# A change to a kernel

A Trainium2 kernel in raw Bass. Each change is traced through the code before it is run; then its result is given, and at the end why.

## The inputs

From the reference program:

~~~python
D_MODEL = 1024
BATCH = 1
SEQ = 256
DEPTH = 2
MOBA_HEADS = 8
HEAD_DIM = 64
MOBA_BLOCK = 256
MOBA_TOPK = 3
MOBA_Q_CHUNK = 16
MLA_HEADS = 8
MLA_Q_LORA = 384
MLA_KV_LORA = 256
MLA_NOPE = 64
MLA_ROPE = 32
MLA_V = 64
ROPE_THETA = 10000.0
DIFF_HEADS = 4
DIFF_QK = 64
DIFF_V = 2 * DIFF_QK
PLE_DIM = 256
Q_BLOCK = 128
NORM_EPS = 1e-5
NEG = -1e30
MOBA_W = MOBA_HEADS * HEAD_DIM
MLA_W = MLA_HEADS * MLA_V
DIFF_W = DIFF_HEADS * DIFF_V
DIFF_QK_W = DIFF_HEADS * 2 * DIFF_QK
IN_SIZES = (MOBA_W, MOBA_W, MOBA_W, MOBA_W,
            MLA_Q_LORA, MLA_KV_LORA, MLA_ROPE, MLA_W,
            DIFF_QK_W, DIFF_QK_W, DIFF_W, DIFF_W)
IN_WIDTH = sum(IN_SIZES)
N_BRANCH = 3
ALPHA = (2 * DEPTH) ** 0.25
BETA = (8 * DEPTH) ** -0.25
D_MIX = D_MODEL
GROUP_DIM = 64
W_A = D_MIX // 4
W_SSD = D_MIX // 2
W_CONF = D_MIX - W_A - W_SSD
A_CONV = 3
SSD_HEAD_DIM = 64
SSD_HEADS = W_SSD // SSD_HEAD_DIM
SSD_GROUPS = 2
SSD_STATE = 128
SSD_CONV = 4
SSD_CHUNK = 128
CONF_KERNEL = 31
def setup_inputs(seed=0):
    out = dict(first_inputs(seed))
    for name, value in second_inputs(seed + 1).items():
        if name != "x":
            out[name + "_2"] = value
    return out
def setup_inputs(seed=0):
    import zlib
    import numpy as np
    out = dict(_drawn_inputs(seed))
    spreads = {}
    factors = {'mla_q_norm_g': 8.0,
     'mla_kv_norm_g': 8.0,
     'diff_lambda': 2.862,
     'diff_subln_g': 8.0,
     'b_merge': 8.0,
     'conf_ln_g_2': 4.339,
     'conf_ln_b_2': 5.741,
     'norm_final_2': 8.107,
     'conv_ssd_b_2': 3.349,
     'ssd_norm_w_2': 3.432,
     'norm_ffn_2': 2.703}
    for name, (base, spread) in spreads.items():
        noise = np.random.default_rng([zlib.crc32(name.encode()), seed]).standard_normal(out[name].shape)
        drawn = base * np.exp(spread * noise) if base else spread * noise
        out[name] = __import__('jax').numpy.asarray(drawn.astype(out[name].dtype))
    for name, factor in factors.items():
        out[name] = (out[name] * factor).astype(out[name].dtype)
    return out
~~~

## The kernel

This version passes the check below. Parts that the changes do not touch are left out, as marked.

~~~python
from contextlib import ExitStack
import numpy as np
import concourse.bass as bass
from concourse import mybir
F32 = mybir.dt.float32
ACT = mybir.ActivationFunctionType
ALU = mybir.AluOpType
AX = mybir.AxisListType
P = 128
S = 256
TT = S // P
D = 1024
DT = D // P
LAYERS = 2
HEADS = 8
HD = 64
ROPE = 32
MLA_D = HD + ROPE
# ... lines 19 to 26 left out
RING = 3
# ... lines 28 to 31 left out
BANKS = 4
# ... lines 33 to 40 left out
C_IDENT, C_DIST, C_MASK, C_TRI, C_MASKT, C_ROT, C_COS, C_SIN, C_LAM, C_DESC, C_IOTA, C_END = (
# ... lines 42 to 81 left out
    def __init__(self, handle, per=0):
        self.h, self.per = handle, per
    def at(self, turn, n):
        return turn * self.per + n
class Groups:
# ... lines 87 to 92 left out
    def index(self, name):
        return self.names.index(name)
    def nth(self, g):
        return sum(o == self.owner[g] for o in self.owner[:g + 1])
    def count(self, owner):
        return sum(o == owner for o in self.owner)
    def wait_full(self, eng, turn, name):
        eng.wait_ge(self.full.h, self.full.at(turn, self.index(name) + 1))
        return self.index(name) % self.banks
    def wait_drained(self, eng, turn, name):
        g = self.index(name)
        s = self.drained[self.owner[g]]
        eng.wait_ge(s.h, s.at(turn, self.nth(g)))
    def wait_bank(self, eng, turn, name):
        g = self.index(name)
        if g >= self.banks:
            self.wait_drained(eng, turn, self.names[g - self.banks])
# ... lines 110 to 138 stand in the diff
    + [("w_out", c, 256, 8) for c in range(0, 1024, 256)]
    + [("w_pg", c, 256, 8) for c in range(0, 1024, 256)])
assert len(UNITS1) % RING == 0
SPLIT1 = ([f"{h}{x}{n}" for h in "ad" for x in "qkv" for n in range(2)] + ["mc0", "mc1"]
# ... lines 143 to 146 left out
SPLIT_AT = [u for u, kind in enumerate(KINDS1) if kind == "split"]
# ... lines 148 to 157 left out
def build_kernel(nc, a, out):
    ctx = ExitStack()
    with ctx:
        def sb(name, shape, stack=ctx):
            return stack.enter_context(nc.sbuf_tensor(name, shape, F32))
        def sb_r(name, shape, stack=ctx):
            return stack.enter_context(nc.sbuf_tensor(name, shape, mybir.dt.float32r))
        def sem(name):
            return ctx.enter_context(nc.semaphore(name))
        def signal(name, per=0):
            return Signal(sem(name), per)
        bank = [ctx.enter_context(nc.psum_tensor(f"bank{i}", [P, 512], F32)) for i in range(8)]
# ... lines 170 to 175 left out
        cst = sb("cst", [P, C_END])
        xT = sb("xT", [P, DT, S])
        m0 = ExitStack()
        xh = sb_r("x_high", [P, DT, S], m0)
# ... lines 180 to 186 stand in the diff
        m1 = ExitStack()
        aqk = sb("aqk", [P, 8, S], m1)
        dqk = sb("dqk", [P, 8, S], m1)
# ... lines 190 to 196 stand in the diff
        mv = sb("mv", [P, TT, 512], m1)
        rot = sb("rot", [P, 2, 512], m1)
        zs = sb("zs", [P, 12, S], m1)
        gates = sb("gates", [P, 8, S], m1)
        xl = sb_r("x_low", [P, DT, S], m1)
# ... lines 202 to 208 stand in the diff
        psum_ = sb("sums", [P, 8], m1)
        pinv = sb("pinv", [P, 8], m1)
        lam_p = sb("lam_p", [P, 2, HD], m1)
# ... lines 212 to 219 stand in the diff
        cat = sb("cat", [P, DT, S], m2)
        rs2 = sb("rs2", [P, 4, S], m2)
# ... lines 222 to 267 left out
        landed = [signal(f"w_landed{i}", 16 * len(UNITS1) // RING) for i in range(RING)]
# ... lines 269 to 272 left out
        hi_done, lo_done = (signal(n, 2 * len(SPLIT1)) for n in ("w_high_done", "w_low_done"))
        used = signal("split_half_used", len(SPLIT1))
# ... lines 275 to 283 stand in the diff
        par_in = signal("params_landed", 16)
        full = signal("group_full", sum(n not in STEPS for n, _ in ORDER1))
        dr_a = signal("drained_by_scalar", sum(o == "a" for _, o in ORDER1))
        dr_v = signal("drained_by_vector", sum(o == "v" for _, o in ORDER1))
        G1 = Groups([x for x in ORDER1 if x[0] not in STEPS], full, dr_a, dr_v)
# ... lines 289 to 292 left out
        z_tanh = signal("z_tanh", 6)
        ms_std, ms_done = (signal(n, 1) for n in ("latent_std", "latent_normed"))
        dn_sq, dn_std = (signal(n, 1) for n in ("diff_squares", "diff_std"))
# ... lines 296 to 300 left out
        mgd = signal("merged", 8)
        r_ready = signal("r_ready", 4)
        r2_ready = signal("r_gated", 4)
# ... lines 304 to 310 stand in the diff
            return (u + RING) % RING_E
        def expert_unit(u, cols, k):
            return ring_e[:, slot_e(u), 0:k * cols].rearrange("p (k n) -> p k n", n=cols)
        def views(b, n=2):
            return bank[b][:, :].rearrange("p (t s) -> p t s", t=n)
# ... lines 316 to 334 left out
        split_at2 = [u for u, kind in enumerate(kinds2) if kind == "split"]
# ... lines 336 to 351 left out
        out_full, out_done = signal("out_rows_ready"), sem("out_written")
        full2 = signal("group2_full", len(ORDER2))
        d2a = signal("drained2_by_scalar", sum(o == "a" for _, o in ORDER2))
        d2v = signal("drained2_by_vector", sum(o == "v" for _, o in ORDER2))
        G2 = Groups(ORDER2, full2, d2a, d2v, BANKS2)
        rt_full = signal("router_full")
        over_ready = signal("over_list_ready")
        def unit_used(eng, turn, m, s=0):
# ... lines 360 to 378 stand in the diff
                sp.dma_start(unit_view(u % RING, unit[3], unit[4]), source(*unit)).then_inc(
                    landed[u % RING].h, 16)
            def load(turn, e, m, name, half, step, s=0):
                rows = a[name][0]
                if name == "moe_w_down_2":
                    dram = rows[bass.ds(e, 1), bass.ds(step * 512 + half * S, S), :]
                    view = expert_unit(m, 1024, 2)
                else:
                    dram = rows[bass.ds(e, 1), half * 512:half * 512 + 512, bass.ds(step * 512, 512)]
# ... lines 388 to 433 left out
        sq_ready, std_ready = signal("norm_squares", 4), signal("norm_std", 1)
# ... lines 435 to 440 left out
        cf_sq, cf_std, cf_half, cf_t, cf_done = (signal(n, 1) for n in (
            "conf_squares", "conf_std", "conf_scaled", "conf_tanh", "conf_done"))
        yz_r, yz_sq, yz_std, yn_done, ac_done = (signal(n, k) for n, k in (
            ("yz_ready", 1), ("yz_squares", 1), ("yz_std", 1), ("yn_done", 1), ("branch_a_done", 1)))
        x_up = signal("x_updated")
        pad0, eps_set = sem("pads_cleared"), sem("eps_set")
# ... lines 447 to 460 left out
        nrm = {n: signal("norm_x_" + n) for n in ("sq", "full", "log", "std", "h")}
        fin_full = signal("result_full")
        @block.tensor
        def _(pe):
# ... lines 465 to 481 left out
            def split_project_first(b, slot, lo_at, x, count, wait_high, wait_low):
# ... lines 483 to 491 left out
                for kk in range(DT):
                    if kk % 2 == 0:
                        wait_low(kk // 2)
                    for t in range(2):
                        ins = mm(views(b)[:, t, :], wh[:, kk, t * P:(t + 1) * P], x[1][:, kk, :], False,
                                 kk == DT - 1, share=True)
                        if kk == DT - 1:
                            ins.then_inc((used if t == 0 else count).h, 1)
            def split_values(b, slot, lo_at, x, count):
                wh, wl = (w[:, slot, :].rearrange("p (k n) -> p k n", n=S) for w in (whi, wlo))
                pe.wait_ge(lo_done.h, lo_at + 1)
                for t in range(TT):
                    rows = slice(t * P, (t + 1) * P)
                    for kk in range(DT):
                        mm(views(b)[:, t, :], x[0][:, kk, rows], wh[:, kk, :], kk == 0, False)
# ... lines 507 to 519 stand in the diff
            def layer_body(layer):
# ... lines 521 to 527 left out
                def take(cols, k):
                    u = turn_to("plain")
                    s = landed[u % RING]
                    pe.wait_ge(s.h, s.at(layer, 16 * (u // RING + 1)))
                    return unit_view(u % RING, cols, k)
                def take_split(name):
                    turn_to("split")
                    q = splits[0]
                    splits[0] += 1
# ... lines 537 to 542 stand in the diff
                    for t in range(2):
# ... lines 544 to 608 left out
                for name, who in ORDER1:
# ... lines 610 to 634 left out
                    elif name == "pt":
                        w = take(256, 2)
                        b = begin(name)
                        for kk in range(2):
# ... lines 639 to 647 stand in the diff
                        if j == 0:
                            w = take(1024, 2)
                            G1.wait_drained(pe, layer, "pt")
                        project(name, w[:, :, 256 * j:256 * j + 256], peT, 2)
# ... lines 652 to 655 left out
                    elif name[:1] == "r":
                        if name == "rk":
                            G1.wait_drained(pe, layer, "mc2")
                            src, width = kr[0:MLA_D, :], S
# ... lines 660 to 704 left out
                    elif name in ("lm", "lv"):
                        b = begin(name)
                        owed[0] = w_free if name == "lm" else None
                        src, ready = (merged, r2_ready) if name == "lm" else (sq, ln_sq)
                        for kk in range(DT):
                            if kk % 2 == 0:
                                pe.wait_ge(ready.h, ready.at(layer, kk // 2 + 1))
                            ins = mm(views(b)[:, 0, :], ONES[D], src[:, kk, :], kk == 0, kk == DT - 1)
# ... lines 713 to 723 stand in the diff
                return w_free if u and kinds2[u - 1] == "plain" else None
# ... lines 725 to 730 left out
            def take(cols, k):
                u = turn_to("plain")
                unit_wait(pe, first_units + u)
# ... lines 734 to 1069 left out
        def _(act):
            def fn(dst, src, func, **kw):
                return nc.scalar.activation(dst, src, func, **kw)
            def copy(dst, src, scale=1.0):
                return nc.scalar.activation(dst, src, ACT.Copy, scale=scale)
            def split(slot, landed_at, q_slot, free, halves=(0, 1)):
                act.wait_ge(landed[slot].h, landed_at)
                for t in halves:
# ... lines 1078 to 1102 stand in the diff
                        fn(sc[:, m, 0:S], sc[:, m, 0:S], ACT.Exp, bias=nmax[:, m:m + 1],
                           accum_out=psum_[:, m:m + 1])
                        ins = fn(sc[:, m, S:384], sc[:, m, S:384], ACT.Exp, bias=nmax[:, 4 + m:5 + m],
# ... lines 1106 to 1114 left out
                def take_y(n):
                    kind, b = BATCHES[n]
                    act.wait_ge(pv_full.h, pv_full.at(layer, n + 1))
                    t0 = {"moba": 0, "mla": 4, "diff": 8}[kind] + 2 * b
# ... lines 1119 to 1131 stand in the diff
                    b = G1.wait_full(act, layer, f"mg{j}")
                    if j >= 4:
                        G1.wait_drained(act, layer, f"b{'abc'[j // 4 - 1]}{j % 4}")
                    for t in range(2):
                        ins = fn(gates[:, 2 * (j % 4) + t, :], views(b)[:, t, :], ACT.Tanh, scale=0.5,
                                 bias=par2[:, 2 * j + t:2 * j + t + 1])
                    ins.then_inc(dr_a.h, 1)
# ... lines 1139 to 1213 stand in the diff
                take_turned(5)
# ... lines 1215 to 1217 left out
                after("mg3")
# ... lines 1219 to 1231 stand in the diff
                        act.wait_ge(centred.h, centred.at(layer, j + 1))
# ... lines 1233 to 1245 stand in the diff
            def split2(i, free, times=0, halves=(0, 1)):
                n = first_units + split_at2[i]
                split(n % RING, times + 16 * (n // RING + 1), i % 2, free, halves)
            def high2(m, name, halves=(0, 1)):
                i = m * (len(SPLIT2) + 2 * FD) + SPLIT2.index(name)
                before = SPLIT2[SPLIT2.index(name) - 2]
                def free(t):
                    if t == 0:
                        act.wait_ge(used.h, first_splits + i - 1)
# ... lines 1255 to 1257 left out
            def high_ffn(g, halves=(0, 1)):
                def free(t):
                    if g >= 2 and t == 0:
                        act.wait_ge(used.h, first_splits + len(SPLIT2) + g - 1)
                    elif g >= 2:
                        act.wait_ge(ff_full.h, g - 1)
                    elif t == 0:
                        act.wait_ge(used.h, first_splits + len(SPLIT2) + g - 1)
                    else:
                        G2.wait_full(act, 0, SPLIT2[len(SPLIT2) + g - 2])
                split2(len(SPLIT2) + g, free, halves=halves)
            def high_parts(k):
# ... lines 1270 to 1283 stand in the diff
                    elif j == 0:
# ... lines 1285 to 1291 stand in the diff
                fn(ta[:, 0], views(b), ACT.Tanh, scale=0.5).then_inc(d2a.h, 1)
                high2(m, "xb1")
                act.wait_ge(pad0, 3)
                def pad(j):
                    b = G2.wait_full(act, m, f"xb{j}")
                    copy(xp[:, 2 * j:2 * j + 2, SSD_TAPS - 1:], views(b)).then_inc(d2a.h, 1)
                def tanh_x(j):
                    act.wait_ge(xc_half.h, xc_half.at(m, j + 1))
                    fn(xth[:, 2 * j:2 * j + 2, :], xc[:, 2 * j:2 * j + 2, :], ACT.Tanh).then_inc(xc_t.h, 1)
# ... lines 1301 to 1339 left out
                def exps(j):
                    G2.wait_drained(act, m, f"acb{j}")
                    fn(em[:, 2 * j:2 * j + 2, :], em[:, 2 * j:2 * j + 2, :], ACT.Exp, scale=-1.0).then_inc(em_exp.h, 1)
# ... lines 1343 to 1348 left out
                tanh_z(1)
# ... lines 1350 to 1360 stand in the diff
                for j in range(4):
                    if n < 3:
                        G2.wait_drained(act, n - 1, f"wo{j}")
                    square(j).then_inc(nrm["sq"].h, 1)
# ... lines 1365 to 1371 stand in the diff
            high_ffn(1)
            def gate(step, half, b):
                act.wait_ge(ff_full.h, step)
                fn(ta[:, half], views(b), ACT.Tanh, scale=0.5).then_inc(ff_t.h, 1)
# ... lines 1376 to 1475 left out
        def _(dve):
            link_at = [0, 0]
            def tt_(dst, x, z, op):
                return nc.vector.tensor_tensor(dst, x, z, op)
            def ts(dst, x, s1, s2=None, op0=ALU.mult, op1=None):
                if op1 is None:
                    return nc.vector.tensor_scalar(dst, x, s1, None, op0)
                return nc.vector.tensor_scalar(dst, x, s1, s2, op0, op1)
# ... lines 1484 to 1486 left out
            def link(ins):
                link_at[0] += 1
# ... lines 1489 to 1495 stand in the diff
                def softmax(n):
# ... lines 1497 to 1523 left out
                def silu2(name, i, k):
                    b = G1.wait_full(dve, layer, name)
                    dve.wait_ge(z_tanh.h, z_tanh.at(layer, k + 1))
                    stt(zs[:, 2 * k:2 * k + 2, :], tmp[:, i, :].rearrange("p (t s) -> p t s", t=2), 1.0,
                        views(b), ALU.add, ALU.mult).then_inc(dr_v.h, 1)
# ... lines 1529 to 1545 left out
                ts(par2[:, 0:24], par[:, P_BM:P_BM + 24], 0.5).then_inc(halfb.h, 1)
                ts(par2[:, 24:25], par[:, P_SUB:P_SUB + 1], par[:, P_LAM + 1:P_LAM + 2])
                lv = par[:, P_LQK:P1_END].rearrange("p (a b d) -> p a b d", b=2, d=HD)
# ... lines 1549 to 1552 left out
                link(tt_(lam[:, 2:3], lam[:, 3:4], par[:, P_LAM:P_LAM + 1], ALU.subtract))
                softmax(0)
                drain("dk0", dqk[:, 4:6, :])
# ... lines 1556 to 1569 stand in the diff
                    n = 1 if name == "rk" else 2
                    r = slice(HD, MLA_D)
# ... lines 1572 to 1575 left out
                    tt_(turned, got, table(C_SIN), ALU.mult).then_inc(dr_v.h, 1)
# ... lines 1577 to 1579 left out
                rope("rk", kr[HD:MLA_D, :].unsqueeze(1), 0).then_inc(kroped.h, 1)
                for j in range(4):
                    rope(f"rq{j}", qb[HD:MLA_D, 2 * j:2 * j + 2, :], j + 1).then_inc(rope_q.h, 1)
# ... lines 1583 to 1589 stand in the diff
                gate(0)
                softmax(4)
                silu2("bz0", 0, 2)
                silu2("bz1", 1, 3)
# ... lines 1594 to 1604 stand in the diff
                dve.wait_ge(y_ready.h, y_ready.at(layer, 6))
                gate(1)
                for c, br in enumerate("abc"):
                    for j in range(4):
# ... lines 1609 to 1611 left out
                        dst = merged[:, 2 * j:2 * j + 2, :]
                        if c == 0:
                            stt(dst, g, 1.0, views(b), ALU.add, ALU.mult).then_inc(dr_v.h, 1)
# ... lines 1615 to 1625 left out
                for j in range(4):
# ... lines 1627 to 1629 left out
                    stt(merged[:, 2 * j:2 * j + 2, :], u, 0.5, r1[:, 2 * j:2 * j + 2, :], ALU.mult, ALU.add).then_inc(
                        r2_ready.h, 1)
                b = G1.wait_full(dve, layer, "lm")
                for j in range(4):
# ... lines 1634 to 1651 stand in the diff
                tt_(hl[:, pair, :], h[:, pair, :], hh[:, pair, :].bitcast(F32), ALU.subtract).then_inc(
                    hl_ready.h, 1)
            def low2(i, t):
                n = first_units + split_at2[i]
                dve.wait_ge(hi_done.h, 2 * (first_splits + i) + t + 1)
                tt_(half_of(wlo[:, i % 2, :], t), half_of(ring[:, n % RING, :], t),
                    half_of(whi[:, i % 2, :], t).bitcast(F32), ALU.subtract).then_inc(lo_done.h, 1)
            def mixer(m):
                def drain(name):
                    return G2.wait_full(dve, m, name)
                def low(name, halves=(0, 1)):
                    for t in halves:
                        low2(m * (len(SPLIT2) + 2 * FD) + SPLIT2.index(name), t)
# ... lines 1665 to 1879 left out
            def low(turn, m, s=0):
                dve.wait_ge(eh_done.h, turn * UNITS_E + s * 6 + (m + 1))
                tt_(ewl[:, m % SPLITS_E, :], ring_e[:, slot_e(m), :], ewh[:, m % SPLITS_E, :].bitcast(F32),
                    ALU.subtract).then_inc(el_done.h, 1)
# ... lines 1884 to 2030 left out
            for n in range(4):
                dve.wait_ge(fin_full.h, n + 1)
# ... lines 2033 to 2039 stand in the diff
            nc.gpsimd.memset(ones[:, 3], 1.0 / P).then_inc(ones_set, 1)
            nc.gpsimd.memset(zeros[:, 0:256], 0.0).then_inc(w_free.h, RING)
            nc.gpsimd.memset(kr[0:HD, :], 0.0).then_inc(ones_set, 1)
            nc.gpsimd.memset(zeros[:, 256:512], 0.0).then_inc(ones_set, 1)
            def low(slot, q_slot, hi_at):
                for t in range(2):
                    pool.wait_ge(hi_done.h, hi_at + t)
# ... lines 2047 to 2061 stand in the diff
            for m in range(LAYERS):
                if m == 0:
                    pool.wait_ge(x_ready.h, b1_end)
# ... lines 2065 to 2116 left out
~~~

## The check

Each version is built for the chip and then run in the instruction-level simulator with its race detector on. The run must end, and the outputs must be finite and agree with the reference within bounds. A version can fail by a data race, a semaphore race, a deadlock, NaN or inf, wrong values, a read of memory that it has not written, or a refusal by the build. The simulator fills memory that was never written with NaN and refuses most reads of bytes that still belong to an earlier tile. The race detector takes semaphore waits and drains, with what follows from them, as order. Queue order serves between TensorE's matmuls and transposes, except in the row-tile case below; on another engine it does not order a compute instruction's write after an earlier compute instruction's read, whatever the distance. It also counts as data races, when nothing orders them, two engines on one PSUM bank and 32-partition quadrant, reads included; two matmuls from different row tiles of one tiling mode into one bank and quadrant; and two Pool instructions in which different Q7 cores both read or both write the same 16 partitions, the cores being counted from each operand's start partition. A wait on an engine's compute instruction covers its earlier compute instructions. Most reads of SBUF or PSUM bytes last written under another tensor's name are refused, padding included.

## Change 1, to the kernel above

~~~diff
--- before.py
+++ after.py
@@ -110,29 +110,30 @@
         return g % self.banks
 BATCHES = [("moba", 0), ("moba", 1), ("diff", 0), ("diff", 1), ("mla", 0), ("mla", 1)]
 ORDER1 = [
+    ("pt", "a"), ("pl0", "a"), ("pl1", "a"), ("pl2", "a"), ("pl3", "a"),
     ("aq0", "a"), ("aq1", "a"), ("ak0", "v"), ("ak1", "v"), ("av0", "a"), ("av1", "a"), ("A", 0),
-    ("dq0", "a"), ("dq1", "a"), ("B", 0), ("dk0", "v"), ("dk1", "v"), ("V", 0), ("A", 1),
-    ("dv0", "a"), ("dv1", "a"), ("B", 1), ("mc0", "a"), ("mc1", "a"), ("V", 1), ("A", 2),
-    ("mc2", "a"), ("pt", "a"), ("pl0", "a"), ("pl1", "a"), ("ms", "v"), ("B", 2), ("pl2", "a"),
-    ("pl3", "a"), ("V", 2), ("A", 3), ("uq0", "a"), ("uq1", "a"), ("uq2", "a"), ("uq3", "a"),
+    ("dq0", "a"), ("dq1", "a"), ("dk0", "v"), ("B", 0), ("dk1", "v"), ("V", 0), ("A", 1),
+    ("dv0", "a"), ("dv1", "a"), ("B", 1), ("mc0", "a"), ("V", 1), ("A", 2),
+    ("mc1", "a"), ("mc2", "a"), ("ms", "a"), ("B", 2), ("az0", "v"), ("V", 2), ("A", 3),
+    ("uq0", "a"), ("uq1", "a"), ("uq2", "a"), ("uq3", "a"),
     ("rk", "v"), ("rq0", "v"), ("rq1", "v"), ("kn0", "a"), ("kn1", "a"), ("kn2", "a"),
     ("kn3", "a"), ("rq2", "v"), ("rq3", "v"), ("mv0", "v"), ("mv1", "v"), ("B", 3),
-    ("az0", "v"), ("az1", "v"), ("V", 3), ("A", 4), ("bz0", "v"), ("bz1", "v"), ("B", 4),
-    ("cz0", "v"), ("cz1", "v"), ("V", 4), ("A", 5), ("dn0", "v"), ("dn1", "v"),
+    ("az1", "v"), ("V", 3), ("A", 4), ("bz0", "v"), ("bz1", "v"), ("B", 4),
+    ("cz0", "v"), ("cz1", "v"), ("V", 4), ("A", 5), ("dn0", "a"), ("dn1", "a"),
     ("mg0", "a"), ("mg1", "a"), ("B", 5), ("mg2", "a"), ("mg3", "a"), ("V", 5),
 ] + [(f"ba{j}", "v") for j in range(4)] + [
     x for c, br in ((1, "b"), (2, "c"))
     for x in [(f"mg{4 * c + j}", "a") for j in range(4)] + [(f"b{br}{j}", "v") for j in range(4)]] + [
     (f"ou{j}", "a") for j in range(4)] + [(f"pg{j}", "a") for j in range(4)] + [
-    ("lm", "v"), ("lv", "v")]
+    ("lm", "v"), ("lv", "a")]
 STEPS = ("A", "B", "V")
 UNITS1 = (
-    [("w_in", c, 256, 8) for c in range(0, 1536, 256)]
+    [("p", 0, 256, 2), ("w_ple", 0, 1024, 2)]
+    + [("w_in", c, 256, 8) for c in range(0, 1536, 256)]
     + [("w_in", c, 256, 8) for c in range(3232, 3232 + 1536, 256)]
-    + [("w_in", 2048, 256, 8), ("w_in", 2304, 256, 8), ("w_in", 2560, 160, 8)]
-    + [("p", 0, 256, 2), ("w_ple", 0, 1024, 2)]
+    + [("w_in", 2048, 256, 8), ("w_in", 2304, 256, 8), ("w_in", 2560, 160, 8), ("w_in", 1536, 256, 8)]
     + [("w_uq", c, 192, 3) for c in range(0, 768, 192)] + [("w_ukv", 0, 1024, 2)]
-    + [("w_in", c, 256, 8) for c in (1536, 1792, 2720, 2976, 4768, 5024)]
+    + [("w_in", c, 256, 8) for c in (1792, 2720, 2976, 4768, 5024)]
     + [x for n, w in enumerate(("w_a", "w_b", "w_c"))
        for x in [("w_merge", 1024 * n + c, 256, 8) for c in range(0, 1024, 256)]
        + [(w, c, 512, 4) for c in (0, 512)]]
@@ -180,7 +181,7 @@
         m0.close()
         sq = sb("sq", [P, DT, S])
         ones = sb("ones", [P, 4, P])
-        eps = sb("eps", [P, 1])
+        eps = sb("eps", [P, 2])
         zeros = ctx.enter_context(nc.sbuf_tensor("zeros", [P, 512], mybir.dt.bfloat16))
         ident = cst[:, C_IDENT:C_IDENT + P]
         ONES = {D: ones[:, 0], Q_LORA: ones[:, 1], KV_LORA: ones[:, 2], P: ones[:, 3]}
@@ -190,7 +191,6 @@
         av = sb("av", [P, TT, 512], m1)
         dv = sb("dv", [P, TT, 512], m1)
         cq = sb("cq", [P, 5, S], m1)
-        cn = sb("cn", [P, 5, S], m1)
         kr = sb("kr", [P, S], m1)
         qb = sb("qb", [P, HEADS, S], m1)
         kb = sb("kb", [P, HEADS, S], m1)
@@ -202,7 +202,7 @@
         y = sb("y", [P, 12, S], m1)
         sc = sb("sc", [P, 4, 384], m1)
         pT = sb("pT", [P, 4, 384], m1)
-        peT = sb("peT", [P, 2, S], m1)
+        pleT = sb("pleT", [P, DT, S], m1)
         tmp = sb("tmp", [P, 2, 512], m1)
         rstd = sb("rstd", [P, 4, S], m1)
         nmax = sb("nmax", [P, 8], m1)
@@ -212,8 +212,9 @@
         lam = sb("lam", [P, 4], m1)
         par = sb("par", [P, P1_END], m1)
         par2 = sb("par2", [P, 32], m1)
-        pleT, merged = aqk, dqk
+        cn, merged = cq, dqk
         r1, ou = qb, kb
+        peT = sc[:, :, :].rearrange("p m c -> p (m c)")[:, 0:2 * S].rearrange("p (k s) -> p k s", s=S)
         m1.close()
         m2 = ExitStack()
         h = sb("h", [P, DT, S], m2)
@@ -275,9 +276,15 @@
         xh_ready, xl_ready = signal("x_high_ready", 4), signal("x_low_ready", 4)
         h_part, hh_ready, hl_ready = (signal(n, 4) for n in ("h_tiles_ready", "h_high_ready", "h_low_ready"))
         first_units = len(UNITS1) * LAYERS
+        def split_unit(layer, q):
+            if q < len(SPLIT1):
+                return layer * len(UNITS1) + SPLIT_AT[q]
+            if layer + 1 < LAYERS:
+                return (layer + 1) * len(UNITS1) + SPLIT_AT[q - len(SPLIT1)]
+            return first_units + split_at2[q - len(SPLIT1)]
         def unit_wait(eng, n):
             eng.wait_ge(landed[n % RING].h, 16 * (n // RING + 1))
-        cst_in, x_in = sem("constants_landed"), sem("x_landed")
+        ident_in, cst_in, x_in = sem("identity_landed"), sem("constants_landed"), sem("x_landed")
         ones_set = sem("ones_set")
         x0_full = sem("x_transposed")
         x_ready = signal("x_ready", DT)
@@ -304,7 +311,7 @@
         ln_sq, ln_std, normed = (signal(n, k) for n, k in (
             ("ln_squares", 4), ("ln_std", 1), ("ln_scaled", DT)))
         centred = signal("ln_centred", 3)
-        vlink = signal("vector_step", 34)
+        vlink = signal("vector_step")
         def unit_view(slot, cols, k):
             return ring[:, slot, 0:k * cols].rearrange("p (k n) -> p k n", n=cols)
         def slot_e(u):
@@ -360,19 +367,20 @@
             eng.wait_ge(e_used.h, turn * UNITS_E + s * 6 + (m + 1))
         @block.sync
         def _(sp):
-            sp.dma_start(cst[:, :], a["cst"]).then_inc(cst_in, 16)
+            sp.dma_start(cst[:, 0:P], a["cst"][:, 0:P]).then_inc(ident_in, 16)
             sp.dma_start(sq[:, :, :].rearrange("p (t a) s -> p t (a s)", t=TT),
                          a["x"][0].rearrange("(t p) d -> p t d", p=P)).then_inc(x_in, 16)
-            with sp.Fori(0, LAYERS) as layer:
+            for layer in range(LAYERS):
                 for u, (name, c0, cols, k) in enumerate(UNITS1):
                     s, n = slot_freed(KINDS1, u) if u >= RING else (w_free, u + 1)
                     sp.wait_ge(s.h, s.at(layer, n))
                     src = {"p": "p", "w_a": "w_branch_a", "w_b": "w_branch_b", "w_c": "w_branch_c",
                            "w_pg": "w_ple_gate", "w_uq": "mla_w_uq", "w_ukv": "mla_w_ukv"}.get(name, name)
-                    dram = a[src][bass.ds(layer, 1), 0:k * P, c0:c0 + cols] if name != "p" else \
-                        a["p"][bass.ds(layer, 1), 0, :, :]
-                    dram = dram.rearrange("o (k p) n -> p (o k) n", p=P)
-                    sp.dma_start(unit_view(u % RING, cols, k), dram).then_inc(landed[u % RING].h, 16)
+                    dram = a[src][layer, 0:k * P, c0:c0 + cols] if name != "p" else a["p"][layer, 0, :, :]
+                    sp.dma_start(unit_view(u % RING, cols, k), dram.rearrange("(k p) n -> p k n", p=P)).then_inc(
+                        landed[u % RING].h, 16)
+                    if layer == 0 and u == RING - 1:
+                        sp.dma_start(cst[:, P:], a["cst"][:, P:]).then_inc(cst_in, 16)
             for u, unit in enumerate(units2):
                 s, n = slot_freed(kinds2, u) if u >= RING else (w_free, u + 1)
                 sp.wait_ge(s.h, s.at(LAYERS, n))
@@ -507,13 +515,13 @@
                         mm(views(b)[:, t, :], x[1][:, kk, rows], wh[:, kk, :], False, False)
                         ins = mm(views(b)[:, t, :], x[0][:, kk, rows], wl[:, kk, :], False, kk == DT - 1)
                     ins.then_inc((used if t == 0 else count).h, 1)
-            pe.wait_ge(cst_in, 16)
+            pe.wait_ge(ident_in, 16)
             pe.wait_ge(x_in, 16)
             xtok = sq[:, :, :].rearrange("p (t a) s -> p t (a s)", t=TT)
             for b in range(4):
                 for t in range(2):
                     for tt in range(TT):
-                        ins = pe.transpose(views(b)[:, t, tt * P:(tt + 1) * P],
+                        ins = pe.transpose(views(4 + b)[:, t, tt * P:(tt + 1) * P],
                                            xtok[:, tt, (2 * b + t) * P:(2 * b + t + 1) * P], ident)
                 ins.then_inc(x0_full, 1)
             pe.wait_ge(ones_set, 6)
@@ -537,6 +545,9 @@
                     assert SPLIT1[q] == name
                     return q % 2, lo_done.at(layer, 2 * q + 1), (xh, xl), full
                 def begin(name):
+                    g = G1.index(name)
+                    if g < BANKS and layer:
+                        G1.wait_drained(pe, layer - 1, [n for i, n in enumerate(G1.names) if i % BANKS == g][-1])
                     return G1.wait_bank(pe, layer, name)
                 def project(name, w, x, k, m=P, wait_x=None):
                     b = begin(name)
@@ -639,9 +650,6 @@
                             for t in range(TT):
                                 ins = pe.transpose(views(b)[:, kk, t * P:(t + 1) * P],
                                                    w[:, t, kk * P:(kk + 1) * P], ident)
-                                if kk + t == 0:
-                                    ins.then_inc(owed[0].h, 1)
-                        owed[0] = None
                         ins.then_inc(full.h, 1)
                     elif name[:2] == "pl":
                         j = int(name[2])
@@ -713,11 +721,13 @@
                         ins.then_inc(full.h, 1)
                     else:
                         if name == "aq0":
+                            if layer == 0:
+                                pe.wait_ge(cst_in, 16)
                             split_project_first(begin(name), *take_split(name), wait_x_high, wait_x_low)
                         else:
                             split_project(begin(name), *take_split(name))
                 assert unit[0] == len(UNITS1)
-            with pe.Fori(0, LAYERS) as layer:
+            for layer in range(LAYERS):
                 layer_body(layer)
             unit, splits = [0], [0]
             def owed_by(u):
@@ -1078,25 +1088,40 @@
                     if free:
                         free(t)
                     copy(half_of(whi[:, q_slot, :], t), half_of(ring[:, slot, :], t)).then_inc(hi_done.h, 1)
-            act.wait_ge(eps_set, 1)
+            act.wait_ge(eps_set, 2)
             def split1(layer, q):
-                u = SPLIT_AT[q] if q < len(SPLIT1) else len(UNITS1) + SPLIT_AT[q - len(SPLIT1)]
-                before = SPLIT1[q - 2]
+                n = split_unit(layer, q)
                 def free(t):
+                    if q >= 2:
+                        turn, before = layer, SPLIT1[q - 2]
+                    elif layer:
+                        turn, before = layer - 1, SPLIT1[q - 2]
+                    else:
+                        return
                     if t == 0 and before[1] != "v":
-                        act.wait_ge(used.h, used.at(layer, q - 1))
+                        act.wait_ge(used.h, layer * len(SPLIT1) + q - 1)
                     else:
-                        G1.wait_full(act, layer, before)
-                split(u % RING, landed[0].at(layer, 16 * (u // RING + 1)), q % 2, free)
-            for q in range(2):
-                split(SPLIT_AT[q], 16, q, None)
+                        G1.wait_full(act, turn, before)
+                split(n % RING, 16 * (n // RING + 1), q % 2, free)
+            def drain(layer, name, dst, scale=1.0, rows=slice(0, P)):
+                b = G1.wait_full(act, layer, name)
+                copy(dst, views(b)[rows], scale).then_inc(dr_a.h, 1)
+            def drain_ple(layer, j):
+                drain(layer, f"pl{j}", pleT[:, 2 * j:2 * j + 2, :])
+            def inv_std(dst, src, e, log, at_log):
+                fn(dst, src, ACT.Ln, bias=eps[:, e:e + 1]).then_inc(log, 1)
+                act.wait_ge(log, at_log)
+                return fn(dst, dst, ACT.Exp, scale=-0.5)
+            def drained_at(layer, name):
+                return dr_a.at(layer, G1.nth(G1.index(name)))
             for b in range(4):
                 act.wait_ge(x0_full, b + 1)
-                copy(xT[:, 2 * b:2 * b + 2, :], views(b)).then_inc(x_ready.h, 2)
+                copy(xT[:, 2 * b:2 * b + 2, :], views(4 + b)).then_inc(x_ready.h, 2)
+            drain(0, "pt", peT)
+            split1(0, 0)
+            for j in range(4):
+                drain_ple(0, j)
             def layer_body(layer):
-                def drain(name, dst, scale=1.0, rows=slice(0, P)):
-                    b = G1.wait_full(act, layer, name)
-                    copy(dst, views(b)[rows], scale).then_inc(dr_a.h, 1)
                 def exps(n):
                     act.wait_ge(sc_max.h, sc_max.at(layer, n + 1))
                     for m in range(4):
@@ -1119,13 +1144,11 @@
                     copy(y[:, t0:t0 + 2, :], views(7)).then_inc(y_ready.h, 1)
                 def after(name):
                     split1(layer, SPLIT1.index(name) + 2)
-                def gate_tanh(names, first):
-                    for i, name in enumerate(names):
-                        b = G1.wait_full(act, layer, name)
-                        if first + i >= 2:
-                            G1.wait_drained(act, layer, ["az0", "az1", "bz0", "bz1", "cz0", "cz1"][first + i - 2])
-                        fn(tmp[:, i, :], bank[b][:, :], ACT.Tanh, scale=0.5).then_inc(z_tanh.h, 1)
-                        after(name)
+                def gate_tanh(name, k):
+                    b = G1.wait_full(act, layer, name)
+                    if k >= 2:
+                        G1.wait_drained(act, layer, ["az0", "az1", "bz0", "bz1", "cz0", "cz1"][k - 2])
+                    fn(tmp[:, k % 2, :], bank[b][:, :], ACT.Tanh, scale=0.5).then_inc(z_tanh.h, 1)
                 def merge_gate(j):
                     if j not in (3, 7, 10, 11):
                         after(f"mg{j}")
@@ -1139,75 +1162,83 @@
                     if j == 7:
                         after("mg7")
                 scale = HD ** -0.5
+                split1(layer, 1)
                 after("aq0")
-                drain("aq0", aqk[:, 0:2, :], scale)
+                drain(layer, "aq0", aqk[:, 0:2, :], scale)
                 after("aq1")
-                drain("aq1", aqk[:, 2:4, :], scale)
+                drain(layer, "aq1", aqk[:, 2:4, :], scale)
                 after("ak0")
                 after("ak1")
                 after("av0")
-                drain("av0", av[:, :, 0:S])
+                drain(layer, "av0", av[:, :, 0:S])
                 after("av1")
-                drain("av1", av[:, :, S:512])
+                drain(layer, "av1", av[:, :, S:512])
                 act.wait_ge(lamp.h, lamp.at(layer, 1))
                 fn(lam[:, 0:2], lam[:, 0:2], ACT.Exp).then_inc(lame.h, 1)
                 exps(0)
                 after("dq0")
-                drain("dq0", dqk[:, 0:2, :], scale)
+                drain(layer, "dq0", dqk[:, 0:2, :], scale)
                 after("dq1")
-                drain("dq1", dqk[:, 2:4, :], scale)
+                drain(layer, "dq1", dqk[:, 2:4, :], scale)
+                after("dk0")
                 take_turned(0)
-                after("dk0")
                 after("dk1")
                 take_y(0)
                 exps(1)
                 after("dv0")
-                drain("dv0", dv[:, :, 0:S])
+                drain(layer, "dv0", dv[:, :, 0:S])
                 after("dv1")
-                drain("dv1", dv[:, :, S:512])
+                drain(layer, "dv1", dv[:, :, S:512])
                 take_turned(1)
-                for i, name in enumerate(("mc0", "mc1")):
-                    b = G1.wait_full(act, layer, name)
+                def latent(i):
+                    b = G1.wait_full(act, layer, f"mc{i}")
                     copy(cq[:, 2 * i:2 * i + 2, :], views(b))
                     fn(gates[:, 2 * i:2 * i + 2, :], views(b), ACT.Square).then_inc(dr_a.h, 1)
+                after("mc0")
+                latent(0)
                 take_y(1)
                 exps(2)
+                latent(1)
                 b = G1.wait_full(act, layer, "mc2")
                 copy(cq[:, 4, :], views(b)[:, 0, :])
                 fn(gates[:, 4, :], views(b)[:, 0, :], ACT.Square)
                 copy(kr[HD:MLA_D, :], views(b)[HD:MLA_D, 1, :]).then_inc(dr_a.h, 1)
-                drain("pt", peT[:, :, :])
-                for j in range(2):
-                    drain(f"pl{j}", pleT[:, 2 * j:2 * j + 2, :])
-                G1.wait_drained(act, layer, "ms")
-                fn(rstd[:, 0:2, :], rstd[:, 0:2, :], ACT.Sqrt).then_inc(ms_std.h, 1)
+                b = G1.wait_full(act, layer, "ms")
+                inv_std(rstd[:, 0:2, :], views(b), 1, dr_a.h, drained_at(layer, "ms")).then_inc(ms_std.h, 1)
                 take_turned(2)
-                for j in range(2, 4):
-                    drain(f"pl{j}", pleT[:, 2 * j:2 * j + 2, :])
+                gate_tanh("az0", 0)
                 take_y(2)
                 exps(3)
                 for j in range(4):
-                    drain(f"uq{j}", qb[0:MLA_D, 2 * j:2 * j + 2, :], MLA_D ** -0.5, slice(0, MLA_D))
+                    drain(layer, f"uq{j}", qb[0:MLA_D, 2 * j:2 * j + 2, :], MLA_D ** -0.5, slice(0, MLA_D))
                 for j in range(4):
-                    drain(f"kn{j}", kb[0:HD, 2 * j:2 * j + 2, :], 1.0, slice(0, HD))
-                    if j % 2:
-                        after(f"mc{j // 2}")
+                    drain(layer, f"kn{j}", kb[0:HD, 2 * j:2 * j + 2, :], 1.0, slice(0, HD))
+                after("mc1")
+                after("az0")
                 act.wait_ge(kroped.h, kroped.at(layer, 1))
                 copy(kb[HD:MLA_D, :, :], kr[HD:MLA_D, :].unsqueeze(1).broadcast_to([ROPE, HEADS, S])).then_inc(
                     kall.h, 1)
                 take_turned(3)
-                gate_tanh(("az0", "az1"), 0)
+                gate_tanh("az1", 1)
+                after("az1")
                 take_y(3)
                 act.wait_ge(y_ready.h, y_ready.at(layer, 4))
                 fn(gates[:, 0:4, :], y[:, 8:12, :], ACT.Square).then_inc(dn_sq.h, 1)
                 exps(4)
-                gate_tanh(("bz0", "bz1"), 2)
+                for n in range(2):
+                    gate_tanh(f"bz{n}", 2 + n)
+                    after(f"bz{n}")
                 take_turned(4)
-                gate_tanh(("cz0", "cz1"), 4)
+                for n in range(2):
+                    gate_tanh(f"cz{n}", 4 + n)
+                    after(f"cz{n}")
                 take_y(4)
                 exps(5)
+                for n in range(2):
+                    b = G1.wait_full(act, layer, f"dn{n}")
+                    fn(rstd[:, 2 * n:2 * n + 2, :], views(b), ACT.Ln, bias=eps[:, 0:1]).then_inc(dr_a.h, 1)
                 G1.wait_drained(act, layer, "dn1")
-                fn(rstd[:, :, :], rstd[:, :, :], ACT.Sqrt).then_inc(dn_std.h, 1)
+                fn(rstd[:, :, :], rstd[:, :, :], ACT.Exp, scale=-0.5).then_inc(dn_std.h, 1)
                 act.wait_ge(halfb.h, halfb.at(layer, 1))
                 merge_gate(0)
                 merge_gate(1)
@@ -1219,13 +1250,13 @@
                 for j in range(4, 12):
                     merge_gate(j)
                 for j in range(4):
-                    drain(f"ou{j}", ou[:, 2 * j:2 * j + 2, :], 0.5)
+                    drain(layer, f"ou{j}", ou[:, 2 * j:2 * j + 2, :], 0.5)
                 for j in range(4):
                     b = G1.wait_full(act, layer, f"pg{j}")
                     if j >= 2:
                         act.wait_ge(r2_ready.h, r2_ready.at(layer, j - 1))
                     fn(tmp[:, j % 2, :], bank[b][:, :], ACT.Tanh, scale=0.5).then_inc(dr_a.h, 1)
-                    if j >= 2:
+                    if j == 2 or (j == 3 and layer == LAYERS - 1):
                         after(f"mg{8 + j}")
                 for j in range(4):
                     if j < 3:
@@ -1233,13 +1264,21 @@
                     else:
                         G1.wait_drained(act, layer, "lm")
                     fn(sq[:, 2 * j:2 * j + 2, :], r1[:, 2 * j:2 * j + 2, :], ACT.Square).then_inc(ln_sq.h, 1)
-                G1.wait_drained(act, layer, "lv")
-                fn(rstd[:, 0, :], rstd[:, 0, :], ACT.Sqrt).then_inc(ln_std.h, 1)
+                b = G1.wait_full(act, layer, "lv")
+                inv_std(rstd[:, 0, :], views(b)[:, 0, :], 0, dr_a.h, drained_at(layer, "lv")).then_inc(ln_std.h, 1)
+                ahead = layer + 1 < LAYERS
+                if ahead:
+                    drain(layer + 1, "pt", peT)
                 for t in range(DT):
                     act.wait_ge(normed.h, normed.at(layer, t + 1))
                     fn(xT[:, t, :], r1[:, t, :], ACT.Identity, bias=par[:, P_LB + t:P_LB + t + 1]).then_inc(
                         x_ready.h, 1)
-            with act.Fori(0, LAYERS) as layer:
+                    if ahead and t == 3:
+                        drain_ple(layer + 1, 0)
+                if ahead:
+                    for j in range(1, 4):
+                        drain_ple(layer + 1, j)
+            for layer in range(LAYERS):
                 layer_body(layer)
             def square(j):
                 return fn(sq[:, 2 * j:2 * j + 2, :], xT[:, 2 * j:2 * j + 2, :], ACT.Square)
@@ -1270,14 +1309,9 @@
                 for n in range(4):
                     act.wait_ge(h_part.h, h_part.at(k, n + 1))
                     copy(hh[:, 2 * n:2 * n + 2, :], h[:, 2 * n:2 * n + 2, :]).then_inc(hh_ready.h, 1)
-            def inv_std(dst, src, signal_log, at_log):
-                fn(dst, src, ACT.Ln, bias=eps[:, 0:1]).then_inc(signal_log, 1)
-                act.wait_ge(signal_log, at_log)
-                return fn(dst, dst, ACT.Exp, scale=-0.5)
             def mixer(m):
-                def drained_at(name):
-                    g = G2.index(name)
-                    return d2a.at(m, G2.nth(g))
+                def drained2_at(name):
+                    return d2a.at(m, G2.nth(G2.index(name)))
                 for j in range(4):
                     if m:
                         act.wait_ge(x_up.h, j + 1)
@@ -1285,7 +1319,7 @@
                         act.wait_ge(x_ready.h, b1_end)
                     square(j).then_inc(sq_ready.h, 1)
                 b = G2.wait_full(act, m, "ms")
-                inv_std(rs2[:, 0, :], views(b)[:, 0, :], d2a.h, drained_at("ms")).then_inc(std_ready.h, 1)
+                inv_std(rs2[:, 0, :], views(b)[:, 0, :], 0, d2a.h, drained2_at("ms")).then_inc(std_ready.h, 1)
                 high_parts(2 * m)
                 high2(m, "xb0")
                 b = G2.wait_full(act, m, "gg")
@@ -1350,11 +1384,11 @@
                 act.wait_ge(yz_r.h, yz_r.at(m, 1))
                 fn(sq[:, 0:4, :], cat[:, 2:6, :], ACT.Square).then_inc(yz_sq.h, 1)
                 b = G2.wait_full(act, m, "gn")
-                inv_std(rs2[:, 2:4, :], views(b), d2a.h, drained_at("gn")).then_inc(yz_std.h, 1)
+                inv_std(rs2[:, 2:4, :], views(b), 0, d2a.h, drained2_at("gn")).then_inc(yz_std.h, 1)
                 G2.wait_drained(act, m, "cm")
                 fn(sq[:, 4:6, :], gc[:, :, :], ACT.Square).then_inc(cf_sq.h, 1)
                 b = G2.wait_full(act, m, "cv")
-                inv_std(rs2[:, 1, :], views(b)[:, 0, :], d2a.h, drained_at("cv")).then_inc(cf_std.h, 1)
+                inv_std(rs2[:, 1, :], views(b)[:, 0, :], 0, d2a.h, drained2_at("cv")).then_inc(cf_std.h, 1)
                 act.wait_ge(cf_half.h, cf_half.at(m, 1))
                 fn(yt[:, :, :], gc[:, :, :], ACT.Tanh).then_inc(cf_t.h, 1)
             def norm(n):
@@ -1365,7 +1399,7 @@
                 if n == 1:
                     high_ffn(0)
                 act.wait_ge(nrm["full"].h, n)
-                inv_std(rs2[:, 0, :], views(0)[:, 0, :], nrm["log"].h, n).then_inc(nrm["std"].h, 1)
+                inv_std(rs2[:, 0, :], views(0)[:, 0, :], 0, nrm["log"].h, n).then_inc(nrm["std"].h, 1)
             mixer(0)
             norm(1)
             high_parts(1)
@@ -1489,7 +1523,6 @@
                 ins.then_inc(vlink.h, 1)
                 dve.wait_ge(vlink.h, vlink.at(turn[0], link_at[0]))
             def layer_body(layer):
-                turn[0] = layer
                 def drain(name, dst):
                     b = G1.wait_full(dve, layer, name)
                     nc.vector.tensor_copy(dst, views(b)).then_inc(dr_v.h, 1)
@@ -1556,14 +1589,12 @@
                 drain("dk1", dqk[:, 6:8, :])
                 softmax(1)
                 softmax(2)
-                b = G1.wait_full(dve, layer, "ms")
-                ts(rstd[:, 0:2, :], views(b), 1e-6, None, ALU.add).then_inc(dr_v.h, 1)
                 dve.wait_ge(ms_std.h, ms_std.at(layer, 1))
-                link(nc.vector.reciprocal(rstd[:, 0:2, :], rstd[:, 0:2, :]))
                 for t in range(5):
                     ins = stt(cn[:, t, :], cq[:, t, :], par[:, P_GQ + t:P_GQ + t + 1], rstd[:, int(t >= 3), :],
                               ALU.mult, ALU.mult)
                 ins.then_inc(ms_done.h, 1)
+                silu2("az0", 0, 0)
                 softmax(3)
                 def rope(name, dst, j):
                     b = G1.wait_full(dve, layer, name)
@@ -1583,7 +1614,6 @@
                 for t in range(TT):
                     b = G1.wait_full(dve, layer, f"mv{t}")
                     nc.vector.tensor_copy(mv[:, t, :], bank[b][:, :]).then_inc(dr_v.h, 1)
-                silu2("az0", 0, 0)
                 silu2("az1", 1, 1)
                 dve.wait_ge(y_ready.h, y_ready.at(layer, 2))
                 G1.wait_drained(dve, layer, "az1")
@@ -1594,11 +1624,7 @@
                 silu2("cz0", 0, 4)
                 silu2("cz1", 1, 5)
                 softmax(5)
-                for j in range(2):
-                    b = G1.wait_full(dve, layer, f"dn{j}")
-                    ts(rstd[:, 2 * j:2 * j + 2, :], views(b), 1e-5, None, ALU.add).then_inc(dr_v.h, 1)
                 dve.wait_ge(dn_std.h, dn_std.at(layer, 1))
-                link(nc.vector.reciprocal(rstd[:, :, :], rstd[:, :, :]))
                 link(stt(y[:, 8:12, :], y[:, 8:12, :], par2[:, 24:25], rstd[:, :, :], ALU.mult, ALU.mult))
                 G1.wait_drained(dve, layer, "cz1")
                 gate(2)
@@ -1634,18 +1660,12 @@
                     pair = slice(2 * j, 2 * j + 2)
                     tt_(r1[:, pair, :], merged[:, pair, :], views(b)[:, 0:1, :].broadcast_to([P, 2, S]),
                         ALU.subtract).then_inc((centred if j < 3 else dr_v).h, 1)
-                b = G1.wait_full(dve, layer, "lv")
-                ts(rstd[:, 0, :], views(b)[:, 0, :], 1e-5, None, ALU.add).then_inc(dr_v.h, 1)
                 dve.wait_ge(ln_std.h, ln_std.at(layer, 1))
-                link(nc.vector.reciprocal(rstd[:, 0, :], rstd[:, 0, :]))
                 for t in range(DT):
                     stt(r1[:, t, :], r1[:, t, :], par[:, P_LG + t:P_LG + t + 1], rstd[:, 0, :],
                         ALU.mult, ALU.mult).then_inc(normed.h, 1)
-            dve.wait_ge(x0_full, 4)
-            with dve.Fori(0, LAYERS) as layer:
+            for layer in range(LAYERS):
                 layer_body(layer)
-            assert link_at[0] == vlink.per, f"vector steps of a layer: {link_at[0]}"
-            turn[0], link_at[0] = LAYERS, 0
             def low_part(k, n):
                 dve.wait_ge(hh_ready.h, hh_ready.at(k, n + 1))
                 pair = slice(2 * n, 2 * n + 2)
@@ -2033,7 +2053,8 @@
                 nc.vector.tensor_copy(h[:, 2 * n:2 * n + 2, :], views(n)).then_inc(out_full.h, 1)
         @block.gpsimd
         def _(pool):
-            nc.gpsimd.memset(eps[:, :], 1e-5).then_inc(eps_set, 1)
+            nc.gpsimd.memset(eps[:, 0:1], 1e-5).then_inc(eps_set, 1)
+            nc.gpsimd.memset(eps[:, 1:2], 1e-6).then_inc(eps_set, 1)
             nc.gpsimd.memset(ones[:, 0], 1.0 / D).then_inc(ones_set, 1)
             nc.gpsimd.memset(ones[:, 1], 1.0 / Q_LORA).then_inc(ones_set, 1)
             nc.gpsimd.memset(ones[:, 2], 1.0 / KV_LORA).then_inc(ones_set, 1)
@@ -2047,15 +2068,14 @@
                     nc.gpsimd.tensor_tensor(half_of(wlo[:, q_slot, :], t), half_of(ring[:, slot, :], t),
                                             half_of(whi[:, q_slot, :], t).bitcast(F32), ALU.subtract).then_inc(
                         lo_done.h, 1)
-            for q in range(2):
-                low(SPLIT_AT[q], q, 2 * q + 1)
-            with pool.Fori(0, LAYERS) as layer:
+            def low1(layer, q):
+                low(split_unit(layer, q) % RING, q % 2, 2 * (layer * len(SPLIT1) + q) + 1)
+            low1(0, 0)
+            for layer in range(LAYERS):
                 pool.wait_ge(x_ready.h, x_ready.at(layer, DT))
-                pool.dma_start(par[:, :], a["params1"][bass.ds(layer, 1), :, :].rearrange("o p c -> (o p) c")).then_inc(
-                    par_in.h, 16)
-                for q in range(2, len(SPLIT1) + 2):
-                    u = SPLIT_AT[q] if q < len(SPLIT1) else len(UNITS1) + SPLIT_AT[q - len(SPLIT1)]
-                    low(u % RING, q % 2, hi_done.at(layer, 2 * q + 1))
+                pool.dma_start(par[:, :], a["params1"][layer, :, :]).then_inc(par_in.h, 16)
+                for q in range(1, len(SPLIT1) + (1 if layer + 1 < LAYERS else 2)):
+                    low1(layer, q)
             def low2(i, times=0):
                 n = first_units + split_at2[i]
                 low(n % RING, i % 2, times + (2 * (first_splits + i) + 1))
~~~

### Trace

1. Hunks in order.
- `ORDER1`: `pt`/`pl*` move first, `az0` goes earlier, `ms`, `dn*`, `lv` pass to owner "a". `UNITS1` is reordered to match.
- `eps` becomes [P,2]. `cn` aliases `cq`. `peT` becomes a view of `sc`. `pleT` gets its own 8 KiB.
- `split_unit` is added, `ident_in` is split off `cst_in`, and `vlink` loses its per-layer stride.
- SP: the constants load in two DMAs and the loop is a Python loop.
- PE: the initial transposes go to banks 4-7, `begin` waits across layers, `pt` loses its owed increment, and `aq0` waits `cst_in`.
- ACT: split bookkeeping, `inv_std` with Ln/Exp, early drains of the next layer's `pt`/`pl`.
- DVE: reciprocals, eps adds and `dve.wait_ge(x0_full, 4)` are removed, and `az0` moves.
- Pool: two eps memsets, `low1`, unrolled loop.

2. Group numbers, without steps: pt 0, pl0-3 1-4, aq0 5, av1 10, dq0 11, dk0 13, dk1 14, dv0 15, mc0 17, mc1 18, mc2 19, ms 20, az0 21, uq0 22, rk 26, kn0 29, rq2 33, az1 37, dn0 42, mg0 44, ou0 68, pg0 72, lm 76, lv 77. There are 78 groups, so bank numbering restarts with a shift of 2 at the layer edge. `begin` takes the last name with `i % BANKS == g`: bank 0 lm, bank 1 lv, bank 2 pg2, bank 3 pg3. Those are the true last users, so the edge closes.

3. Do the drain counts match issue order? ACT issues pt, pl0-3, aq0, aq1, av0, av1, dq0, dq1, dv0, dv1, mc0-2, ms, uq, kn, dn, mg, ou, pg, lv, then `drain(layer + 1, "pt", peT)`. That is the "a" order. DVE issues az0 after `softmax(2)` and before rk, as the "v" order has it. The counts agree.

4. Units: p 0, w_ple 1, a 2-7, d 8-13, mc0 14, mc1 15, mc2 16, az0 17, uq 18-21, ukv 22, az1 23, through w_pg 50-53. There are 54, and 54 % 3 = 0. `split1(0, 0)` reads n = 2, slot 2, threshold 16, which SP loads on the initial `w_free` value of 3. Layer 1 gives n = 56, slot 2, threshold 16*19 = 304, and 288 + 16 = 304. This agrees.

5. Split order on ACT in layer 0 is q = 0, 1, then 2 to 31 through `after`, then `after("mg10")`. With 32 names the last is q = 32, which is layer 1's q = 0; the next layer starts at `split1(layer, 1)`. Pool runs `range(1, 33)`, then `range(1, 34)`. Both sequences match, and parity holds because 32 is even. For layer 1, q = 1, `used` must reach 32, the full count of layer 0.

6. Does dropping pt's `owed` increment starve SP? At layer start the last w_pg unit is freed at `lm` through `owed[0] = w_free` followed only by `mm`, so `mm` itself pays what is owed. The p unit is then paid in pl0's `project`, and w_ple in `aq0`'s first `mm`. The body of `mm` is left out, but the `lm` lines support this reading.

7. `peT` lies in `sc`. Layer 1's `pt` is written after ACT has waited for `lv`, long after the score steps. Layer 1's scores reach `sc` after step A0, behind pl3 on PE. The bytes keep the name `sc`. Layer 0's `pleT` readers finish before `r2_ready`, which `lm` waits on, and ACT has waited for `lv`. Closed.

8. `cn` on `cq`: DVE waits `ms_std`, issued by ACT after its `cq` copies and after waits covering them. The update is elementwise in place with same-shaped operands, and PE waits for `ms_done`. For `rstd`, Ln increments `dr_a` and ACT waits `drained_at` before Exp. `eps_set` reaches 2 before any ACT use. For dn, `G1.wait_drained(act, layer, "dn1")` stands between Ln and Exp. These close.

9. `vlink` with stride 0: `at(turn, n)` is n, and `link_at[0]` now grows through both layers and onward, so each wait names its own increment.

10. Constants: the transposes need only columns 0:P under `ident_in`. Table readers on DVE follow groups PE issues after `aq0`, where PE waited `cst_in`. The DMA is issued after unit 2, which needs nothing from PE, so no cycle appears.

11. Banks 4-7 for the first transposes: layer 0's pt writes bank 0 and pl0 bank 1, so ACT's reads of `views(4 + b)` are not disturbed. A0 uses later banks only after aq0 has been drained, and ACT drains it after the x copies. Closed.

12. Removed line: `dve.wait_ge(x0_full, 4)`. What did it order? `xh = sb_r("x_high", [P, DT, S], m0)` is followed by `m0.close()` and then `sq = sb("sq", [P, DT, S])`. Both are 8 KiB per partition and the freed space is taken next, so `sq` lies on `x_high`. The input tokens are DMAed into `sq`, and PE transposes them from `xtok`, a view of `sq`.

13. Who writes `x_high` in layer 0? ACT's printed body does not, and Pool's printed start does not. The wait stood on DVE directly before its layer loop, so the writer is in DVE's left-out lines, with `xh_ready` counting 4 pairs. The natural gate is `x_ready`, raised by 2 per pair: ACT does `act.wait_ge(x0_full, b + 1)` and then `.then_inc(x_ready.h, 2)`.

14. With `x_ready` at 2, only `x0_full >= 1` is implied, so transposes b = 0 are complete. Pair 0 of `x_high` is bytes 0-2047. In `sq` those are token tile 0, columns 0-511. Transposes b = 1 read columns 256-511 of token tile 0, bytes 1024-2047. PE read and DVE write of those bytes have no edge without `x0_full >= 4`. Pair 1 (bytes 2048-4095) likewise meets b = 2 and 3.

15. Could another wait close it? If the left-out lines waited for `x_ready` at 8 before the first write, `x0_full` 4 would follow, but then the removed wait would have been redundant in the earlier version. The four-step `xh_ready` and PE's per-pair `wait_low(kk // 2)` point to per-pair streaming. No added DVE line replaces the wait. Layer 1 is safe, since its `x_ready` follows `lv`, the last reader of `sq`.

16. Space: +8 KiB for `pleT`, minus 5 KiB for `cn` and 2 KiB for `peT`, gives about +1 KiB. The total cannot be formed.

17. Forecast: counts, banks and aliases hold elsewhere. The standing fault is the write of `x_high` over `sq` while later input transposes are still unordered readers, a data race between DVE and PE at the kernel's start. The uncertainty is the left-out DVE gate.

Verdict before the run: it fails with a data race (chance of passing: 24 in 100).

### Result

The version failed with a data race.

~~~text
RaceCondition: Single-core race (core 0)
WRITE(x_high) without proper synchronization with prior op READ(sq) which is PE instruction #5, but this WRITE is only synchronized with PE instructions through #4.
Prior Instruction I-827 :  PE Matmult out=[dt.float32@bank5_set:[[512, 128], [1, 128]]] in=[dt.float32@cst_set:[[1900, 128], [1, 128]], dt.float32@sq_set+256:[[2048, 128], [1, 128]]] start_tensor_calc=True stop_tensor_calc=True is_transpose=True tile_size=(128, 128) tile_position=(0, 0) 
Current Instruction I-11431 : DVE TensorCopy wait:S[x_ready]>=2 out=[dt.float32r@x_high_set:[[2048, 128], [1, 512]]] in=[dt.float32@xT_set:[[2048, 128], [1, 512]]]  update:S[x_high_ready]++1
~~~

## Trying a fix

Steps 12 to 14 found this fault. `WRITE(x_high)` is the DVE copy behind `S[x_ready]>=2`, covering PE through #4, the transposes b = 0; `READ(sq)` is #5, the first of b = 1, at offset 256. A repair has to order all four batches first, as `dve.wait_ge(x0_full, 4)` did.

~~~diff
--- before.py
+++ after.py
@@ -1665,4 +1665,5 @@
                     stt(r1[:, t, :], r1[:, t, :], par[:, P_LG + t:P_LG + t + 1], rstd[:, 0, :],
                         ALU.mult, ALU.mult).then_inc(normed.h, 1)
+            dve.wait_ge(x0_full, 4)
             for layer in range(LAYERS):
                 layer_body(layer)
~~~

The wait puts every initial transpose before the first DVE write of `x_high`, for all four pairs. PE raises `x0_full` to 4 after `ident_in` and `x_in` alone, so no cycle with DVE arises. The risk is a second fault hidden by this early one: the cross-layer bank waits, the new place of `peT` in `sc`, `cn` over `cq`, or the split order across layers. The trace found those closed, partly over left-out lines. Chance of passing: 77 in 100.

The patched version passed the check.

The pass confirms that the restored wait cures the race in the simulator; the patched version was not run on a chip. "A repair has to order all four batches first" asks too much for pair 0, which needs `x0_full` at 2; it is pair 1 that needs 4 and had only 2 through `x_ready`. The wait also puts pair 0 after b = 2 and 3, and one removed line returns. Waiting for 4 in ACT's `act.wait_ge(x0_full, b + 1)` is another place to mend.

## Why change 1 failed

A semaphore raised per piece orders a write only after the readers behind that piece, while the write must follow every reader of the bytes it takes, under whatever name they are read. The removed wait for 4 covered all sixteen transposes before the change.

The Trainium skill's architecture overview says engines run in parallel unless a semaphore separates them and calls unsynchronised access to the same memory a real hazard. A chip could transpose overwritten tokens.

The trace in hindsight. The forecast was right. Steps 12 to 14 decided it: the shared bytes, the removed wait, and `x_ready` at 2 implying only the first group. Step 14's "no edge without `x0_full >= 4`" asks too much for pair 0, whose bytes are read by b = 0 and 1 alone, so a wait for 2 would do there; pair 1, read by b = 2 and 3, needs 4.

Steps 13 and 15 rested on left-out lines, inferring a DVE writer and per-pair streaming; the message settles both. Steps 6 and 8 also leaned on left-out bodies; the patched version's pass supports them for the simulator.

Step 5's "For layer 1, q = 1, `used` must reach 32" names only the wait of the first half: `used.h` is awaited at 1*32 + 1 - 1 = 32 for t = 0, and t = 1 takes `G1.wait_full(act, turn, before)`.

To carry over. When a wait is deleted, list every buffer it protected, including tensors allocated over closed stacks, and check whether the remaining per-piece semaphore covers all readers of the bytes overwritten, not just its own piece.
